# Manual instruction-order edges for the trunk kernel, widened from the SP queue to every engine

A Trainium2 kernel in Tile, reviewed for correctness before it was run.

## The reference

~~~python
import math
import jax, jax.numpy as jnp
from jax import lax
import numpy as np
D_MODEL = 1024
BATCH = 1
SEQ = 256
DEPTH = 2
N_MIXERS = 4
RMS_EPS = 1e-6
D_FF = ((8 * D_MODEL // 3 + 255) // 256) * 256
DA_HEAD_DIM = 64
DA_HEADS = D_MODEL // (2 * DA_HEAD_DIM)
DA_QBLOCK = 128
RT_HEADS = 4
RT_KEY_DIM = D_MODEL // RT_HEADS
RT_VAL_DIM = 2 * RT_KEY_DIM
RT_CHUNK = 128
SG_WIDTH = 3 * D_MODEL
SG_GROUPS = 8
SG_CHUNK = 128
LRU_WIDTH = ((4 * D_MODEL // 3 + 255) // 256) * 256
LRU_BLOCK = 128
LRU_BLOCKS = LRU_WIDTH // LRU_BLOCK
CONV_WIDTH = 4
RG_C = 8.0
kernel_name = "hybrid_interleaved_macaron_trunk"
def _rms(x, gain):
    x32 = x.astype(jnp.float32)
    y = x32 * lax.rsqrt(jnp.mean(x32 * x32, axis=-1, keepdims=True) + RMS_EPS)
    return (y * gain.astype(jnp.float32)).astype(x.dtype)
def _swiglu(xn, w_in, w_out):
    a, b = jnp.split(xn @ w_in, 2, axis=-1)
    return (jax.nn.silu(a) * b) @ w_out
def _lambda_init(layer_idx):
    return 0.8 - 0.6 * math.exp(-0.3 * layer_idx)
def _diff_attention(xn, w_in, q_gain, k_gain, lam, subln, w_out, lam_init):
    B, T, _ = xn.shape
    H, Dh = DA_HEADS, DA_HEAD_DIM
    q, k, v = jnp.split(xn @ w_in, 3, axis=-1)
    q = _rms(q.reshape(B, T, H, 2, Dh), q_gain) * (Dh ** -0.5)
    k = _rms(k.reshape(B, T, H, 2, Dh), k_gain)
    q = q.transpose(0, 2, 3, 1, 4)
    k = k.transpose(0, 2, 3, 1, 4)
    v = v.reshape(B, T, H, 2 * Dh).transpose(0, 2, 1, 3)
    lam32 = lam.astype(jnp.float32)
    lmbda = (jnp.exp(jnp.sum(lam32[0] * lam32[1])) - jnp.exp(jnp.sum(lam32[2] * lam32[3]))
             + lam_init)
    slopes = 2.0 ** (-8.0 * jnp.arange(1, H + 1, dtype=jnp.float32) / H)
    nb = T // DA_QBLOCK
    q_blocks = q.reshape(B, H, 2, nb, DA_QBLOCK, Dh).transpose(3, 0, 1, 2, 4, 5)
    key_pos = jnp.arange(T)
    def block(args):
        qb, n = args
        q_pos = n * DA_QBLOCK + jnp.arange(DA_QBLOCK)
        s = jnp.einsum('bhmqd,bhmkd->bhmqk', qb, k, preferred_element_type=jnp.float32)
        dist = (q_pos[:, None] - key_pos[None, :]).astype(jnp.float32)
        bias = jnp.where(dist >= 0, -slopes[:, None, None] * dist, -jnp.inf)
        p = jax.nn.softmax(s + bias[None, :, None], axis=-1)
        a = p[:, :, 0] - lmbda * p[:, :, 1]
        return jnp.einsum('bhqk,bhkd->bhqd', a.astype(v.dtype), v)
    o = lax.map(block, (q_blocks, jnp.arange(nb)))
    o = o.transpose(1, 0, 3, 2, 4).reshape(B, T, H, 2 * Dh)
    o = _rms(o, subln) * (1.0 - lam_init)
    return o.reshape(B, T, H * 2 * Dh).astype(xn.dtype) @ w_out
def _retention(xn, w_in, subln, w_out):
    B, T, _ = xn.shape
    H, Dk, Dv, C = RT_HEADS, RT_KEY_DIM, RT_VAL_DIM, RT_CHUNK
    nc = T // C
    proj = xn @ w_in
    q, k, v, g = jnp.split(proj, [H * Dk, 2 * H * Dk, 2 * H * Dk + H * Dv], axis=-1)
    def to_chunks(t, d):
        t = t.astype(jnp.float32).reshape(B, T, H, d).transpose(0, 2, 1, 3)
        return t.reshape(B, H, nc, C, d).transpose(2, 0, 1, 3, 4)
    qc = to_chunks(q, Dk)
    kc = to_chunks(k, Dk) * (Dk ** -0.5)
    vc = to_chunks(v, Dv)
    gamma = 1.0 - 2.0 ** (-5.0 - jnp.arange(H, dtype=jnp.float32))
    log_g = jnp.log(gamma)
    idx = jnp.arange(C, dtype=jnp.float32)
    diff = idx[:, None] - idx[None, :]
    decay_intra = jnp.where(diff >= 0, jnp.exp(jnp.maximum(diff, 0.0) * log_g[:, None, None]), 0.0)
    xi = jnp.exp((idx + 1.0) * log_g[:, None])
    zeta = jnp.exp((C - 1.0 - idx) * log_g[:, None])
    g_chunk = jnp.exp(C * log_g)
    def step(R, inp):
        qq, kk, vv = inp
        att = jnp.einsum('bhqd,bhkd->bhqk', qq, kk) * decay_intra
        o = (jnp.einsum('bhqk,bhkv->bhqv', att, vv)
             + jnp.einsum('bhqd,bhdv->bhqv', qq, R) * xi[:, :, None])
        R = g_chunk[:, None, None] * R + jnp.einsum('bhkd,bhkv->bhdv', kk * zeta[:, :, None], vv)
        return R, o
    R0 = jnp.zeros((B, H, Dk, Dv), jnp.float32)
    _, o = lax.scan(step, R0, (qc, kc, vc))
    o = o.transpose(1, 0, 3, 2, 4).reshape(B, T, H, Dv)
    o = _rms(o, subln).reshape(B, T, H * Dv)
    return (jax.nn.silu(g.astype(jnp.float32)) * o).astype(xn.dtype) @ w_out
def _spatial_gating(xn, w_in, v_gain, w_s, b_s, w_out):
    B, T, _ = xn.shape
    C, G = SG_CHUNK, SG_GROUPS
    nc = T // C
    z = jax.nn.gelu(xn @ w_in)
    u, v = jnp.split(z, 2, axis=-1)
    v = _rms(v, v_gain).reshape(B, nc, C, G, SG_WIDTH // G)
    ws = w_s * jnp.tril(jnp.ones((C, C), w_s.dtype))
    mixed = jnp.einsum('gts,bnsgc->bntgc', ws, v) + jnp.transpose(b_s)[None, None, :, :, None]
    return (u * mixed.reshape(B, T, SG_WIDTH)) @ w_out
def _rglru_block(xn, w_in, conv_w, conv_b, w_a, b_a, w_x, b_x, lam, w_out):
    B, T, _ = xn.shape
    gate_br, xb = jnp.split(xn @ w_in, 2, axis=-1)
    gate = jax.nn.gelu(gate_br)
    xb = lax.conv_general_dilated(
        xb, conv_w[:, None, :].astype(xb.dtype), window_strides=(1,),
        padding=[(CONV_WIDTH - 1, 0)], dimension_numbers=('NWC', 'WIO', 'NWC'),
        feature_group_count=LRU_WIDTH) + conv_b
    xb = xb.astype(jnp.float32)
    xblk = xb.reshape(B, T, LRU_BLOCKS, LRU_BLOCK)
    r = jax.nn.sigmoid(jnp.einsum('btnc,ncd->btnd', xblk, w_a.astype(jnp.float32))
                       .reshape(B, T, LRU_WIDTH) + b_a)
    i = jax.nn.sigmoid(jnp.einsum('btnc,ncd->btnd', xblk, w_x.astype(jnp.float32))
                       .reshape(B, T, LRU_WIDTH) + b_x)
    log_a = -RG_C * r * jax.nn.softplus(-lam.astype(jnp.float32))
    a = jnp.exp(log_a)
    b = jnp.sqrt(jnp.maximum(-jnp.expm1(2.0 * log_a), 1e-12)) * (i * xb)
    def combine(c1, c2):
        a1, b1 = c1
        a2, b2 = c2
        return a1 * a2, a2 * b1 + b2
    _, h = lax.associative_scan(combine, (a, b), axis=1)
    return (h * gate.astype(jnp.float32)).astype(xn.dtype) @ w_out
def setup_inputs(seed: int = 0) -> dict:
    key = jax.random.key(seed)
    keys = iter(jax.random.split(key, 40))
    f32 = jnp.float32
    def nrm(shape, scale):
        return scale * jax.random.normal(next(keys), shape, f32)
    def gain(shape):
        return 1.0 + 0.02 * jax.random.normal(next(keys), shape, f32)
    na, nr, ns, nl = [len(range(m, DEPTH, N_MIXERS)) for m in range(N_MIXERS)]
    D = D_MODEL
    da_width = DA_HEADS * 2 * DA_HEAD_DIM
    rt_in = 2 * RT_HEADS * RT_KEY_DIM + 2 * RT_HEADS * RT_VAL_DIM
    inp = {}
    inp['x'] = jax.random.normal(next(keys), (BATCH, SEQ, D), f32)
    inp['ffn1_norm'] = gain((DEPTH, D))
    inp['ffn1_w_in'] = nrm((DEPTH, D, 2 * D_FF), D ** -0.5)
    inp['ffn1_w_out'] = nrm((DEPTH, D_FF, D), D_FF ** -0.5)
    inp['mix_norm'] = gain((DEPTH, D))
    inp['ffn2_norm'] = gain((DEPTH, D))
    inp['ffn2_w_in'] = nrm((DEPTH, D, 2 * D_FF), D ** -0.5)
    inp['ffn2_w_out'] = nrm((DEPTH, D_FF, D), D_FF ** -0.5)
    inp['da_w_in'] = nrm((na, D, 3 * da_width), D ** -0.5)
    inp['da_q_gain'] = gain((na, DA_HEAD_DIM))
    inp['da_k_gain'] = gain((na, DA_HEAD_DIM))
    inp['da_lambda'] = nrm((na, 4, DA_HEAD_DIM), 0.1)
    inp['da_subln'] = gain((na, 2 * DA_HEAD_DIM))
    inp['da_w_out'] = nrm((na, da_width, D), da_width ** -0.5)
    inp['rt_w_in'] = nrm((nr, D, rt_in), D ** -0.5)
    inp['rt_subln'] = gain((nr, RT_HEADS, RT_VAL_DIM))
    inp['rt_w_out'] = nrm((nr, RT_HEADS * RT_VAL_DIM, D), (RT_HEADS * RT_VAL_DIM) ** -0.5)
    inp['sg_w_in'] = nrm((ns, D, 2 * SG_WIDTH), D ** -0.5)
    inp['sg_v_gain'] = gain((ns, SG_WIDTH))
    inp['sg_w_s'] = nrm((ns, SG_GROUPS, SG_CHUNK, SG_CHUNK), SG_CHUNK ** -0.5)
    inp['sg_b_s'] = 1.0 + nrm((ns, SG_GROUPS, SG_CHUNK), 0.1)
    inp['sg_w_out'] = nrm((ns, SG_WIDTH, D), SG_WIDTH ** -0.5)
    inp['lr_w_in'] = nrm((nl, D, 2 * LRU_WIDTH), D ** -0.5)
    inp['lr_conv_w'] = nrm((nl, CONV_WIDTH, LRU_WIDTH), CONV_WIDTH ** -0.5)
    inp['lr_conv_b'] = nrm((nl, LRU_WIDTH), 0.01)
    inp['lr_w_a'] = nrm((nl, LRU_BLOCKS, LRU_BLOCK, LRU_BLOCK), LRU_BLOCK ** -0.5)
    inp['lr_b_a'] = nrm((nl, LRU_WIDTH), 0.01)
    inp['lr_w_x'] = nrm((nl, LRU_BLOCKS, LRU_BLOCK, LRU_BLOCK), LRU_BLOCK ** -0.5)
    inp['lr_b_x'] = nrm((nl, LRU_WIDTH), 0.01)
    a0 = jax.random.uniform(next(keys), (nl, LRU_WIDTH), f32, 0.9, 0.999)
    s = a0 ** (1.0 / RG_C)
    inp['lr_lambda'] = jnp.log(s) - jnp.log1p(-s)
    inp['lr_w_out'] = nrm((nl, LRU_WIDTH, D), LRU_WIDTH ** -0.5)
    return inp
def reference(x, ffn1_norm, ffn1_w_in, ffn1_w_out, mix_norm, ffn2_norm, ffn2_w_in, ffn2_w_out,
              da_w_in, da_q_gain, da_k_gain, da_lambda, da_subln, da_w_out,
              rt_w_in, rt_subln, rt_w_out,
              sg_w_in, sg_v_gain, sg_w_s, sg_b_s, sg_w_out,
              lr_w_in, lr_conv_w, lr_conv_b, lr_w_a, lr_b_a, lr_w_x, lr_b_x, lr_lambda, lr_w_out):
    for i in range(DEPTH):
        kind = i % N_MIXERS
        j = i // N_MIXERS
        h = x + 0.5 * _swiglu(_rms(x, ffn1_norm[i]), ffn1_w_in[i], ffn1_w_out[i])
        xn = _rms(h, mix_norm[i])
        if kind == 0:
            m = _diff_attention(xn, da_w_in[j], da_q_gain[j], da_k_gain[j], da_lambda[j],
                                da_subln[j], da_w_out[j], _lambda_init(i))
        elif kind == 1:
            m = _retention(xn, rt_w_in[j], rt_subln[j], rt_w_out[j])
        elif kind == 2:
            m = _spatial_gating(xn, sg_w_in[j], sg_v_gain[j], sg_w_s[j], sg_b_s[j], sg_w_out[j])
        else:
            m = _rglru_block(xn, lr_w_in[j], lr_conv_w[j], lr_conv_b[j], lr_w_a[j], lr_b_a[j],
                             lr_w_x[j], lr_b_x[j], lr_lambda[j], lr_w_out[j])
        h = h + m.astype(h.dtype)
        x = h + 0.5 * _swiglu(_rms(h, ffn2_norm[i]), ffn2_w_in[i], ffn2_w_out[i])
    return x
_drawn_inputs = setup_inputs
def setup_inputs(seed=0):
    import zlib
    import numpy as np
    out = dict(_drawn_inputs(seed))
    spreads = {}
    factors = {'ffn1_norm': 3.44,
     'ffn2_norm': 5.571,
     'da_q_gain': 3.296,
     'da_k_gain': 3.255,
     'da_subln': 10.467,
     'rt_subln': 52.193}
    for name, (base, spread) in spreads.items():
        noise = np.random.default_rng([zlib.crc32(name.encode()), seed]).standard_normal(out[name].shape)
        drawn = base * np.exp(spread * noise) if base else spread * noise
        out[name] = __import__('jax').numpy.asarray(drawn.astype(out[name].dtype))
    for name, factor in factors.items():
        out[name] = (out[name] * factor).astype(out[name].dtype)
    return out
~~~

## The kernel before

This version passed the check below.

Parts that the change does not touch are left out, as marked.

~~~python
import math
from contextlib import ExitStack
import numpy as np
import concourse.bass as bass
import concourse.tile as tile
from concourse import mybir
from concourse.masks import make_identity
from concourse._compat import with_exitstack
F32 = mybir.dt.float32
F32R = mybir.dt.float32r
BF16 = mybir.dt.bfloat16
AF = mybir.ActivationFunctionType
ALU = mybir.AluOpType
AX = mybir.AxisListType
P = 128
D = 1024
T = 256
NT = T // P
KD = D // P
FF = 2816
EPS = 1e-6
DA_H = 8
DH = 64
RT_H = 4
DV = 512
LAM_INIT = 0.8 - 0.6 * math.exp(0.0)
FAR = 1e30
ROOT_D = 32.0
TAIL = 2
C_DIST = 0
C_DEC = 384
C_END = C_DEC + RT_H * 384
# ... lines 33 to 47 left out
class Flow:
    SOON = 300
# ... lines 50 to 94 left out
class Weights:
    RAW, PARTS = 6, 4
# ... lines 97 to 139 left out
    def load(self, most=1000):
        while len(self.raws) < min(len(self.loads), most) and self.live < self.RAW - self.lent:
            i = len(self.raws)
            parts, shape, pieces, then = self.loads[i]
            raw = self.pool.tile([P] + shape, F32, tag="raw", name=f"raw{i}", bufs=self.RAW)
# ... lines 145 to 160 left out
    def lend(self, name, dtype, shape):
        self.lent += 1
        return self.pool.tile([P] + shape, dtype, tag="raw", name=name, bufs=self.RAW)
# ... lines 164 to 182 left out
    def round(self):
        flow = self.flow
        if not self.todo:
# ... lines 186 to 193 left out
            hi = self.pool.tile([P] + shape, F32R, tag="hi", name=f"hi{i}", bufs=self.PARTS)
            lo = self.pool.tile([P] + shape, F32R, tag="lo", name=f"lo{i}", bufs=self.PARTS)
# ... lines 196 to 246 left out
def keep_order(tc, start, *engines):
    before = {}
    dep = mybir.DependencyInfo(mybir.DependencyClass.NoSync, mybir.DependencyReason.DATA)
    for ins in issued(tc)[start:]:
        if engines and ins.engine not in engines:
            continue
        if ins.engine in before:
            tc.add_manual_dep(ins, before[ins.engine], dep, reason="order")
        before[ins.engine] = ins.name
@with_exitstack
def trunk_kernel(ctx: ExitStack, tc: tile.TileContext, io, out: bass.AP):
    nc = tc.nc
    const = ctx.enter_context(tc.tile_pool(name="const", bufs=1))
    wpool = ctx.enter_context(tc.tile_pool(name="wpool", bufs=4))
    act = ctx.enter_context(tc.tile_pool(name="act", bufs=1))
    blkp = ctx.enter_context(tc.tile_pool(name="blkp", bufs=9))
    work = ctx.enter_context(tc.tile_pool(name="work", bufs=2))
    small = ctx.enter_context(tc.tile_pool(name="small", bufs=4))
    psum = ctx.enter_context(tc.tile_pool(name="psum", bufs=8, space=bass.MemoryType.PSUM))
# ... lines 266 to 269 left out
    def bank(name):
        return psum.tile([P, 512], F32, tag="ps", name=name)
    def blk(name, dtype, shape):
        return blkp.tile([P] + shape, dtype, tag="blk", name=name)
    h = [act.tile([P, D], F32, tag=f"h{t}", name=f"h{t}") for t in range(NT)]
# ... lines 275 to 281 left out
    ident = const.tile([P, P], F32, name="ident")
    make_identity(nc, ident)
    half = const.tile([P, 8], F32, name="half")
    vec.memset(half, -0.5)
    ones = const.tile([1, P], F32, name="ones")
    vec.memset(ones, 1.0)
    PAIRS = {"a": (2, 3), "b": (5, 6), "c": (8, 9)}
    ITEMS = (
# ... lines 290 to 379 left out
    def sum_halves(out_ap, ps, name):
        rest = work.tile([P, T], F32, tag="hh", name=f"rest_{name}", bufs=4)
# ... lines 382 to 384 left out
    def load_gain(src, scale=1.0, n=D, tag="gain"):
        g = work.tile([P, n], F32, tag=tag, name=f"g{flow.n}_{src.tensor.name}", bufs=1)
# ... lines 387 to 391 left out
    def square_half(t, n, name):
        if n == 0:
            ssp[t] = small.tile([P, 2], F32, tag=f"ssp{t}", name=f"ssp_{name}{t}", bufs=2)
        junk = work.tile([P, 512], BF16, tag="junk", name=f"junk_{name}{t}{n}", bufs=1)
# ... lines 396 to 402 left out
    def inv_rms(ss_ap, n, name):
        r = small.tile([P, n], F32, tag=f"r{n}", name=f"r_{name}")
        nc.gpsimd.tensor_tensor(r, ss_ap, half[:, :n], ALU.pow)
        return r
    def new_xn(name):
        return act.tile([P, KD, 2 * T], F32R, tag="xn", name=f"xn_{name}")
    xs = {}
    def norm_transpose(t, dst, gain, name, sums=None):
        v = small.tile([P, 1], F32, tag="ssv", name=f"v_{name}{t}")
# ... lines 412 to 516 left out
    def ffn(name, before, sums, next_gain, next_sums=None, last=False):
        hT, done, ends = {}, {}, {}
        def gate(tag, src, sign=1.0):
            s = work.tile([P, 256], F32, tag="s", name=f"s_{tag}")
            sca.activation(s, src[:, :256], AF.Silu, scale=sign)
            flow.behind("DVE", flow.free["ACT"])
            g = work.tile([P, 256], F32, tag="hh", name=f"g_{tag}", bufs=4)
# ... lines 524 to 541 left out
        def unit(j):
            ws, gs = [], []
            for t in range(NT):
# ... lines 545 to 554 left out
                if name == "f0" and j == t == 0:
                    keep_order(tc, opening)
            done[j] = flow.spawn(finish_unit(j, gs))
        def units(i, j):
# ... lines 559 to 566 left out
            def out_of(what, ps):
                to = work.tile([P, 512], F32, tag="xs", name=f"{what}_{tag}", bufs=3)
# ... lines 569 to 620 left out
    def attention(before, next_gain, next_sums):
        dist = const.tile([P, 384], F32, name="dist")
        nc.sync.dma_start(dist, io["consts"][:, C_DIST : C_DIST + 384])
        gq = const.tile([P, 1], F32, name="gq")
        gk = const.tile([P, 1], F32, name="gk")
        go = const.tile([P, 1], F32, name="go")
# ... lines 627 to 633 left out
        lam = work.tile([P, 4, DH], F32, tag="a", name="lam")
        nc.sync.dma_start(lam, io["da_lambda"][0].partition_broadcast(P))
        lp = const.tile([P, 2, DH], F32, name="lp")
        vec.tensor_tensor(lp, lam[:, 0::2, :], lam[:, 1::2, :], ALU.mult)
        ls = const.tile([P, 2], F32, name="ls")
        vec.tensor_reduce(ls, lp, AX.X, ALU.add)
        le = const.tile([P, 2], F32, name="le")
        sca.activation(le, ls, AF.Exp)
        nlam = const.tile([P, 1], F32, name="nlam")
        vec.tensor_scalar(nlam, le[:, 1:2], le[:, 0:1], LAM_INIT, ALU.subtract, ALU.subtract)
        def grouped_norm(ps, ng, dim, name, w0, w1):
            sq = work.tile([P, 512], F32, tag="xs", name=f"sq_{name}", bufs=3)
            sca.activation(sq, ps, AF.Square)
            ss = small.tile([P, ng], F32, tag=f"ss{ng}", name=f"ss_{name}")
# ... lines 648 to 651 left out
            qn = work.tile([P, 512], F32, tag="xs", name=f"qn_{name}", bufs=3)
# ... lines 653 to 674 left out
        def head(g, hh, qT, kT, need, wait, res):
# ... lines 676 to 678 left out
            z = small.tile([P, 4], F32, tag="z", name=f"z_{g}{hh}")
            ps_ = []
            for m in range(2):
# ... lines 682 to 691 left out
                sb = work.tile([P, 384], F32, tag="a", name=f"sb_{name}")
                vec.scalar_tensor_tensor(sb, dist, -slope, ps[:, :384], ALU.mult, ALU.add)
                nm = small.tile([P, 2], F32, tag="nm", name=f"nm_{name}")
                p = work.tile([P, 384], F32, tag="sb"[m], name=f"p_{name}")
# ... lines 696 to 706 left out
            rz = small.tile([P, 4], F32, tag="rz", name=f"rz_{g}{hh}")
            vec.reciprocal(rz, z)
            vec.tensor_scalar(rz[:, 2:4], rz[:, 2:4], nlam, None, ALU.mult)
            a = work.tile([P, 384], F32, tag="att", name=f"att_{g}{hh}")
# ... lines 711 to 718 left out
            pt = transposes(f"pa_{g}{hh}", a, 3)
            if hh % 2 == 0:
                res[g, hh // 2] = blk(f"aT_{g}{hh}", F32, [2, 384])
            sca.copy(res[g, hh // 2][:, hh % 2, :], pt[:, :384])
        aTs, oT = {}, {}
        def values(g, v, need, outs):
            po = [bank(f"po_{g}{t}") for t in range(NT)]
            for hh in range(4):
                flow.join(need[hh])
                if hh == 0:
                    yield (800, 5000)[g]
                aT = aTs[g, hh // 2][:, hh % 2, :]
                hs = slice(hh * P, (hh + 1) * P)
                for t, cs, vt, first, last in (
                    (0, slice(0, P), 0, True, True),
                    (1, slice(P, T), 0, True, False),
                    (1, slice(T, 384), 1, False, True),
                ):
                    nc.tensor.matmul(
                        po[t][:, hs], lhsT=aT[:, cs], rhs=v[:, vt, hs], start=first, stop=last
                    )
                flow.now += 670
                yield 0
            norms = [flow.spawn(values_norm(g, t, po[t], outs)) for t in range(NT)]
            yield 0
            flow.join(*norms)
        def values_norm(g, t, po, outs):
            wait = (2500, (3500, 4500)[t])[g]
            pt = yield from grouped_norm(po, 4, 2 * DH, f"o{g}{t}", 3500, wait)
            hi = outs[:, :, 0, t * P : (t + 1) * P]
            lo = outs[:, :, 1, t * P : (t + 1) * P]
            sca.activation(hi, pt, AF.Identity, scale=go)
            flow.behind("DVE", flow.free["ACT"])
            vec.scalar_tensor_tensor(lo, pt, go, hi, ALU.mult, ALU.subtract)
        heads = {}
        for g in range(2):
            qT, tq = proj_heads(gq, f"q{g}", before if g == 0 else (None, None))
            kT, tk = proj_heads(gk, f"k{g}")
            waits = [(11000, 12000)[g] + 4000 * hh for hh in range(4)]
            heads[g] = [
                flow.spawn(head(g, hh, qT, kT, tq + tk, wait, aTs)) for hh, wait in enumerate(waits)
            ]
        tv = []
        for g in range(2):
            v = blk(f"v_{g}", F32, [NT, 512])
            proj_tokens(lambda t, ps, v=v: sca.copy(v[:, t, :], ps))
            oT[g] = wts.lend(f"oT_{g}", F32R, [4, 2, T])
            tv.append(flow.spawn(values(g, v, heads[g], oT[g])))
        def src(k):
            flow.join(tv[k // 4])
            if k == 4 and wts.lent == 2:
                wts.give_back()
            return oT[k // 4][:, k % 4, 0, :], oT[k // 4][:, k % 4, 1, :]
        ready = out_proj(KD, src, 1.0, "dao", next_gain, next_sums)
        wts.give_back()
        return ready
    def retention(before, next_gain, next_sums):
        mT, done = [], []
        def mix(hd, v, qk, sg, sub, dec, pair):
            yield 4000
            sT = bank(f"sT_{hd}")
            for cs, ks, qs in (
                (slice(0, T), slice(0, P), slice(0, T)),
                (slice(T, 384), slice(P, T), slice(P, T)),
            ):
                for dk in range(2):
                    nc.tensor.matmul(
                        sT[:, cs],
                        lhsT=qk[:, 2 + dk, ks],
                        rhs=qk[:, dk, qs],
                        start=dk == 0,
                        stop=dk == 1,
                    )
            flow.now += 1300
            pT = work.tile([P, 384], F32, tag="att", name=f"pT_{hd}")
            vec.tensor_tensor(pT, sT[:, :384], dec, ALU.mult)
            ph = work.tile([P, 384], F32R, tag="s", name=f"ph_{hd}")
            pl = work.tile([P, 384], F32R, tag="b", name=f"pl_{hd}")
            split_to(ph, pl, pT)
            yield 3500
            po = [bank(f"rpo_{hd}{t}") for t in range(NT)]
            for t, cs, vt, first, last in (
                (0, slice(0, P), 0, True, True),
                (1, slice(P, T), 0, True, False),
                (1, slice(T, 384), 1, False, True),
            ):
                for lhs, rhs in ((ph, 0), (ph, 1), (pl, 0)):
                    nc.tensor.matmul(
                        po[t],
                        lhsT=lhs[:, cs],
                        rhs=v[rhs][:, vt, :],
                        start=first and lhs is ph and rhs == 0,
                        stop=last and lhs is pl,
                    )
            flow.now += 2000
            rs = []
            for t in range(NT):
                junk = work.tile([P, 512], BF16, tag="junk", name=f"rj_{hd}{t}", bufs=1)
                ss = small.tile([P, 1], F32, tag="ssr", name=f"ssr_{hd}{t}")
                sca.activation(junk, po[t], AF.Square, accum_out=ss)
                vec.tensor_scalar_add(ss, ss, DV * EPS)
                rs.append(inv_rms(ss, 1, f"rt{hd}{t}"))
            yield from gated(hd, po, rs, sg, pair)
        def gated(hd, po, rs, sg, pair):
            while len(gates[hd]) < NT:
                yield 1000
            ms = []
            for t in range(NT):
                m = work.tile([P, 512], F32, tag="xs", name=f"m_{hd}{t}", bufs=3)
                vec.scalar_tensor_tensor(m, po[t], rs[t], sg[:, t, :], ALU.mult, ALU.mult)
                ms.append(m)
            yield 4500
            for t in range(NT):
                pt = transposes(f"ptm_{hd}{t}", ms[t], 4).rearrange("p (j c) -> p j c", c=P)
                split_to(
                    pair[:, :, 0, t * P : (t + 1) * P], pair[:, :, 1, t * P : (t + 1) * P], pt
                )
                yield 0
        gates = {}
        for hd in range(RT_H):
            dec = work.tile([P, 384], F32, tag="dec", name=f"dec_{hd}", bufs=1)
            nc.sync.dma_start(dec, io["consts"][:, C_DEC + hd * 384 : C_DEC + (hd + 1) * 384])
            sub = load_gain(io["rt_subln"][0, hd], math.sqrt(DV), DV, "sub")
            v = [blk(f"rv_{hd}{i}", F32R, [NT, DV]) for i in range(2)]
            proj_tokens(
                lambda t, ps: split_to(v[0][:, t, :], v[1][:, t, :], ps),
                before if hd == 0 else (None, None),
            )
            qk = blk(f"rqk_{hd}", F32, [4, T])
            for i in range(2):
                part = wts.take()
                for c in range(2):
                    ps = bank(f"pqk_{hd}{i}{c}")
                    mm_cols(ps, part, c)
                    if c == 1:
                        wts.free()
                    sum_halves(qk[:, 2 * i + c, :], ps, f"qk{hd}{i}{c}")
            sg = blk(f"sg_{hd}", F32, [NT, DV])
            pair = wts.lend(f"mT_{hd}", F32R, [4, 2, T])
            mT.append(pair)
            gates[hd] = []
            done.append(flow.spawn(mix(hd, v, qk, sg, sub, dec, pair)))
            def gate(t, ps):
                sca.activation(sg[:, t, :], ps, AF.Silu)
                vec.tensor_tensor(sg[:, t, :], sg[:, t, :], sub, ALU.mult)
                gates[hd].append(t)
            proj_tokens(gate)
        def src(k):
            flow.join(done[k // 4])
            if RT_H - wts.lent < k // 4:
                wts.give_back()
            return mT[k // 4][:, k % 4, 0, :], mT[k // 4][:, k % 4, 1, :]
        ready = out_proj(RT_H * DV // P, src, 1.0, "rto", next_gain, next_sums)
        wts.give_back()
        return ready
    wts.load(1)
    load_x(1)
    wts.load()
    warm = bank("warm")
    for _ in range(3):
        nc.tensor.transpose(warm[:, :P], ident, ident)
    g0 = [bank(f"g0{n}") for n in range(2)]
    for n in range(2):
        nc.tensor.matmul(
            g0[n], lhsT=ones, rhs=g_row[:, n * 512 : (n + 1) * 512], start=True, stop=True
        )
    for _ in range(3):
        nc.tensor.transpose(warm[:, :P], ident, ident)
    xn[0] = new_xn("in")
    flow.urgent += 1
    ready = []
    opening = len(issued(tc))
    for n in range(2):
        square_half(0, n, "in")
    sums = new_sums()
    ready.append(flow.spawn(norm_transpose(0, xn[0], g0, "in")))
    for _ in range(4):
        wts.round()
    for _ in range(2):
        wts.remain()
    flow.join(ready[0])
    for _ in range(2):
        wts.remain()
    for n in range(2):
        square_half(1, n, "in")
    for _ in range(4):
        wts.round()
    wts.remain()
    ready.append(flow.spawn(norm_transpose(1, xn[0], g0, "in", sums)))
    for _ in range(3):
        wts.remain()
    ready = ffn("f0", ready, sums, load_gain(io["mix_norm"][0]))
    sums = new_sums()
    ready = attention(ready, load_gain(io["ffn2_norm"][0]), sums)
    then = new_sums()
    ready = ffn("f1", ready, sums, load_gain(io["ffn1_norm"][1]), then)
    ready = ffn("f2", ready, then, load_gain(io["mix_norm"][1]))
    sums = new_sums()
    ready = retention(ready, load_gain(io["ffn2_norm"][1]), sums)
    ffn("f3", ready, sums, None, last=True)
    keep_order(tc, 0, mybir.EngineType.SP)
    assert wts.freed == len(wts.specs) and not flow.tasks
_INS = [
    "x", "ffn1_norm", "ffn1_w_in", "ffn1_w_out", "mix_norm", "ffn2_norm", "ffn2_w_in", "ffn2_w_out",
    "da_w_in", "da_q_gain", "da_k_gain", "da_lambda", "da_subln", "da_w_out",
    "rt_w_in", "rt_subln", "rt_w_out",
]
def kernel(**inputs):
    import concourse.bacc as _bacc
    from concourse.bass_utils import run_bass_kernel_spmd as _run
    nc = _bacc.Bacc("TRN2", target_bir_lowering=False, num_devices=1)
    arrays, io = {}, {}
    given = {n: np.ascontiguousarray(inputs[n]) for n in _INS} | {"consts": constants()}
    for name, a in given.items():
        arrays[f"in_{name}_dram"] = a
        io[name] = nc.dram_tensor(
            f"in_{name}_dram", a.shape, mybir.dt.from_np(a.dtype), kind="ExternalInput"
        ).ap()
    out = nc.dram_tensor("out_0_dram", (1, T, D), F32, kind="ExternalOutput").ap()
    with tile.TileContext(nc) as tc:
        trunk_kernel(tc, io, out)
    r = _run(nc, [arrays], core_ids=[0])
    return r.results[0]["out_0_dram"]
~~~

## The change

The kernel emits its instructions through `Flow`, which interleaves tasks by an estimated clock, so emission order is already meant as a schedule. The final `keep_order` call used to chain only the SP instructions. It now chains every engine's instructions, from the first to the last, each to its predecessor on the same engine. The scheduler should then follow the hand-made order on PE, ACT, DVE and Pool as well as on the DMA queue.

~~~diff
--- before.py
+++ after.py
@@ -915,9 +915,9 @@
     ready = ffn("f2", ready, then, load_gain(io["mix_norm"][1]))
     sums = new_sums()
     ready = retention(ready, load_gain(io["ffn2_norm"][1]), sums)
     ffn("f3", ready, sums, None, last=True)
-    keep_order(tc, 0, mybir.EngineType.SP)
+    keep_order(tc, 0)
     assert wts.freed == len(wts.specs) and not flow.tasks
 _INS = [
     "x", "ffn1_norm", "ffn1_w_in", "ffn1_w_out", "mix_norm", "ffn2_norm", "ffn2_w_in", "ffn2_w_out",
     "da_w_in", "da_q_gain", "da_k_gain", "da_lambda", "da_subln", "da_w_out",
~~~

## The check

The check is the build for the chip, then a run in the instruction-level simulator with its race detector on. The run must end, and the outputs must be finite and agree with the reference within bounds. The ways it can end:

A. it passes
B. a data race: two accesses to the same memory (SBUF, PSUM or DRAM) that nothing orders, a PSUM bank conflict among them
C. a semaphore race: a wait that different increments can meet, or an increment or clear that is not ordered with a wait and can change what the wait sees
D. deadlock or hang: instructions wait on each other for ever, whether the build finds the cycle, the simulator stops, or the run times out
E. NaN or inf turns up in an output or on the way
F. wrong values: finite, but they differ from the reference by more than the check allows
G. a read of memory that was never written or still holds another tile's data, or an access out of bounds
H. the build refuses the kernel: no space, an operand or instruction that the hardware rules do not allow, or a check of the builder such as low-precision accumulation
I. the chip stops the program with an error

## The review, before the run

**What the edit does.** With no engine named, `if engines and ins.engine not in engines` never skips. Every instruction therefore gets a NoSync edge to the one emitted before it on its engine. No arithmetic, address, dtype or shape changes, and data dependencies are still tracked. The edges point backwards in emission order, so they and the data dependencies alone form no cycle. A cycle can only come in through slot releases.

**Checked and found safe**
- Numerics, layouts and uninitialised reads: operands are the same as in the passing version.
- Races and semaphores: extra order on one engine removes no wait.
- Duplicate edges: `keep_order(tc, opening)` already overlapped the SP call and built.
- Chaining all engines is legal in itself, because the opening section already does it.
- `blk`, 9 slots: a retention head uses four (`rv` twice, `rqk`, `sg`), so two whole heads fit with one spare.
- `raw`, 6 slots: loads stop at `self.live < self.RAW - self.lent`, which counts in emission order.
- `gated` emits nothing until both `sg` halves have been emitted (`while len(gates[hd]) < NT`).
- `dec`, 1 slot: `mix(hd)` needs about 4000 + 1300 of flow time before it reads `dec`. The gate projection that runs meanwhile is probably longer than that.

**Doubtful: slots whose next tile is written, in emission order, before the last read of the previous one.** Free scheduling hides this, since an engine can run later ready work while the first write waits. A full chain does not allow that.

The clearest case is tag "gain", which `load_gain` allocates with `bufs=1`:
1. `ready = ffn("f0", ready, sums, load_gain(io["mix_norm"][0]))` returns tasks. The consumers take them as `before`, so at least token 1's `norm_transpose` is probably not fully emitted yet.
2. The arguments of `attention(ready, load_gain(io["ffn2_norm"][0]), sums)` are evaluated first. The new gain's DMA is therefore emitted now. It needs the only slot, which is free only after the pending norm has read the `mix_norm` gain.
3. `attention` then emits the `dist`, `gq`, `gk`, `go` and `lam` loads. At least `dist` and `lam` are on `nc.sync`, so they stand behind the gain DMA if that is on SP too.
4. Still before any visible use of `before`, it emits `vec.tensor_tensor(lp, lam[:, 0::2, :], ...)`, the reduce, the `Exp` and `nlam`.
5. `before` is first handed over in `proj_heads(gq, "q0", before ...)`, after all of these.

Under the SP-only chain, DVE could run the pending norm first, release the gain slot and unblock SP. Under the full chain, `lp` comes before that norm's DVE work. `lp` waits for `lam`, `lam` for the gain DMA, the gain DMA for the slot, and the slot for a DVE instruction chained after `lp`. One slot and two live tiles make a closed loop.

Retention has the same shape. `load_gain(io["ffn2_norm"][1])` is followed by the `dec` and `sub` loads, and the sqrt(DV) scaling of `sub` probably costs a compute instruction. If that runs on Pool, it would precede the pending norm's `ALU.pow` in `inv_rms`, should that not be emitted yet.

Less certain pressure points are "xs" with 3 slots (two `m` tiles held across `yield 4500`, and `qn` held across waits) and the 8 PSUM banks shared by projections, heads and `values`. Nothing visible caps those counts in emission order.

**What would clear it.** The bodies of `load_gain` and `norm_transpose` and the end of `out_proj` are not shown. If each norm emits its gain read before `ffn` returns, or the gain DMA is on a queue that delays neither `lam` nor the norm, the loop opens. The `before` plumbing argues against the first.

**Least trusted:** `keep_order(tc, 0)` together with the one-slot "gain" tile at the `ffn` to `attention` hand-over. A slot cycle would be found at build.

Chances: A 31%, B 1%, C 1%, D 63%, E 0%, F 1%, G 1%, H 2%, I 0%.

Forecast: D.

## The result

The version deadlocked.

~~~text
DeadlockException: Deadlock detected!
Tile oT_0_2160 (needed by I-2243, InstActivation from kernel.py::93) is waiting for a slot of tag 'raw' of pool 'wpool' (bufs=6); all of that tag's slots are held by raw46_1764, raw47_1821, raw48_1910, raw49_2081, raw50_2117, raw51_2147.
If the tiles on a line above must be live at the same time, raise bufs= for their tag or give some of them another tag.
  line 938, in kernel: with tile.TileContext(nc) as tc:
~~~

## The repair

A later version passed the same check. Against the failing version:

~~~diff
--- before.py
+++ after.py
@@ -910,19 +910,19 @@
     ready = ffn("f0", ready, sums, load_gain(io["mix_norm"][0]))
     sums = new_sums()
     ready = attention(ready, load_gain(io["ffn2_norm"][0]), sums)
     then = new_sums()
     ready = ffn("f1", ready, sums, load_gain(io["ffn1_norm"][1]), then)
     ready = ffn("f2", ready, then, load_gain(io["mix_norm"][1]))
     sums = new_sums()
     ready = retention(ready, load_gain(io["ffn2_norm"][1]), sums)
     ffn("f3", ready, sums, None, last=True)
-    keep_order(tc, 0)
+    keep_order(tc, 0, mybir.EngineType.SP, mybir.EngineType.PE)
     assert wts.freed == len(wts.specs) and not flow.tasks
 _INS = [
     "x", "ffn1_norm", "ffn1_w_in", "ffn1_w_out", "mix_norm", "ffn2_norm", "ffn2_w_in", "ffn2_w_out",
     "da_w_in", "da_q_gain", "da_k_gain", "da_lambda", "da_subln", "da_w_out",
     "rt_w_in", "rt_subln", "rt_w_out",
 ]
 def kernel(**inputs):
     import concourse.bacc as _bacc
     from concourse.bass_utils import run_bass_kernel_spmd as _run
~~~

## Why

**The line at fault.** `keep_order(tc, 0)` names no engine, so every instruction is tied to the one emitted before it on its engine. ACT, DVE and Pool lose the freedom to run later ready work while one instruction waits for a slot.

**Waiter and holders in code order.**
1. `raw46` to `raw51` come from `load`, with `tag="raw"` and six slots (`RAW, PARTS = 6, 4`). They hold their slots, so their first writes are scheduled. One tag's tiles are first written in code order, so those writes come before `oT_0`'s.
2. `oT_0` comes from `oT[g] = wts.lend(f"oT_{g}", F32R, [4, 2, T])` with g = 0, on the same tag.
3. `oT_0` gets its slot at its first write, I-2243, an activation. The only activation shown that writes `oT` is `sca.activation(hi, pt, AF.Identity, scale=go)` in `values_norm`. The reported line 93 lies in left-out text, so this match is by exclusion.
4. The accesses that would release the six holders come after I-2243.

Point 4 is a deduction. Data dependencies and `keep_order` edges all point backwards in emission order. The earliest unscheduled instruction can therefore be held only by a slot. The message reports one slot wait, I-2243. If it reports all of them, everything emitted before I-2243 was scheduled, and each of the six holders has an access emitted later.

**The cycle.** I-2243 waits for a `raw` slot, and a slot waits for a later access to one of the six holders. Such an access on ACT is chained, through the ACT edges, behind I-2243. One on DVE is chained behind `vec.scalar_tensor_tensor(lo, pt, go, hi, ALU.mult, ALU.subtract)`, which reads the `hi` that I-2243 writes. Neither can run first.

**The arithmetic.** Six raws plus one lent tile make seven claims on six slots. The limit `self.live < self.RAW - self.lent` is tested, in the shown lines, only in `load`. `lend` adds one to `lent` and takes a tile, and its shown lines test nothing. With `lent` at 1 the limit falls to five, but six raws already loaded stay until they are consumed. If the name suffixes follow emission, `raw51_2147` was made just before `oT_0_2160`.

The version before had the same claims and passed. It chained only SP over the whole kernel, so a raw could be consumed while I-2243 waited.

**The repair.** `keep_order(tc, 0, mybir.EngineType.SP, mybir.EngineType.PE)` drops the kernel-wide edges on every engine but SP and PE. This removes the cycle itself, since the accesses that free a slot may again run ahead of I-2243. It does not remove the seven claims on six slots, and the kernel still relies on that freedom.

Naming PE is no part of the cure, because SP alone passed too. SP and PE together passing shows that PE order does not close the cycle without the dropped edges. The shorter `keep_order(tc, opening)` chains every engine over the opening in all three versions and is not the fault.

To open this cycle with full chains kept, one could try to have emission finish with a raw before a lent tile's first write, to give the tag more slots, or to give the lent tiles another tag. None of these was run.

**Not settled.** The code that consumes the raws is left out, so which of ACT, DVE or Pool closes the cycle is unknown. So is whether other slot cycles lay later in the kernel.

## On a chip

The build raises the exception at the `with tile.TileContext(nc) as tc:` line, so no program reaches a chip. If that order and those slot waits were emitted anyway, the engines would wait for ever: the Trainium skill's "PSUM — Partial Sum Buffer" page says ScalarE, VectorE and GpSimdE queues are strict FIFO, and its "Debugging Trainium Hangs" page lists unsatisfiable dependencies as a cause of hangs. No chip run is shown.

## The review in hindsight

The letter was right and so was the rule behind it: a full chain can fail where a slot's next tile is first written, in emission order, before the last read of the tile holding it, because "Free scheduling hides this".

The place was wrong. The review cleared the tag that deadlocked: "`raw`, 6 slots: loads stop at `self.live < self.RAW - self.lent`, which counts in emission order." That step assumed the limit covers both users of the tag. The shown lines of `lend` do only `self.lent += 1` and a tile allocation, with no test of `live`. Six live raws followed by one lend make seven claims, and the lent tile's first write, on ACT, comes later, in `values_norm`. Those lines were enough to move `raw` to the doubtful list.

The review put its trust test on the one-slot "gain" tile between `ffn` and `attention`. The message does not name that tag. On the ACT chain `le` precedes I-2243, so `lam` and `lp` must have been scheduled, and that loop did not close. The review did say that left-out bodies could open it. Its retention variant lies after the stop and was neither confirmed nor refuted.

## What to carry to other kernels

When order edges are added to compute engines, check every shared tag in emission order: where the claims live at a first write exceed its slots, an access that frees a slot must still be able to run ahead of that write, not stand behind it through the edges and data dependencies. Where a slot counter guards a tag, check whether every path that allocates from the tag tests the counter; here `load` did and the shown lines of `lend` did not. Widen such a chain one engine at a time: SP alone and SP with PE built and passed, while all engines deadlocked.
